# A change to a kernel

A Trainium2 kernel in Tile for eight cores. Each change is traced through the code before it is run; then its result is given, and at the end why.

## The inputs

From the reference program:

~~~python
D_MODEL = 2048
BATCH = 1
SEQ = 512
DEPTH = 1
CHUNK = 64
N_META = 16
D_RWKV = 1024
RWKV_HEAD = 64
N_RWKV_HEADS = D_RWKV // RWKV_HEAD
D_DECAY_LORA = 64
D_AAA_LORA = 64
D_CONV = 1024
CONV_GROUP = 64
CONV_WIDTH = 3
RMS_EPS = 1e-6
LNX_EPS = 64e-5
RW_COLS = 4 * D_RWKV + D_DECAY_LORA + D_AAA_LORA
CV_COLS = 4 * D_CONV
IN_COLS = RW_COLS + CV_COLS
D_MIX = D_RWKV + D_CONV
kernel_name = "hymba_rwkv7_shortconv_block"
_drawn_inputs = setup_float32
def setup_float32(seed: int = 0) -> dict:
    key = jax.random.key(0)
    ks = jax.random.split(key, 20)
    f32 = jnp.float32
    x = jax.random.normal(ks[0], (BATCH, SEQ, D_MODEL), f32)
    meta_tokens = jax.random.normal(ks[1], (N_META, D_MODEL), f32)
    norm_in_g = 1.0 + 0.05 * jax.random.normal(ks[2], (DEPTH, D_MODEL), f32)
    w_in = jax.random.normal(ks[3], (DEPTH, D_MODEL, IN_COLS), f32) * D_MODEL ** -0.5
    mu_shift = jax.random.uniform(ks[4], (DEPTH, RW_COLS), f32)
    w0 = jax.random.uniform(ks[5], (DEPTH, D_RWKV), f32, minval=-6.0, maxval=1.0)
    w_lora_up = jax.random.normal(ks[6], (DEPTH, D_DECAY_LORA, D_RWKV), f32) * D_DECAY_LORA ** -0.5
    a0 = 0.1 * jax.random.normal(ks[7], (DEPTH, D_RWKV), f32)
    a_lora_up = jax.random.normal(ks[8], (DEPTH, D_AAA_LORA, D_RWKV), f32) * D_AAA_LORA ** -0.5
    k_k = 0.85 + 0.05 * jax.random.normal(ks[9], (DEPTH, D_RWKV), f32)
    k_a = 1.0 + 0.05 * jax.random.normal(ks[10], (DEPTH, D_RWKV), f32)
    r_k = 0.1 * jax.random.normal(ks[11], (DEPTH, N_RWKV_HEADS, RWKV_HEAD), f32)
    lnx_g = 1.0 + 0.05 * jax.random.normal(ks[12], (DEPTH, D_RWKV), f32)
    lnx_b = 0.01 * jax.random.normal(ks[13], (DEPTH, D_RWKV), f32)
    conv_w = jax.random.normal(ks[14], (DEPTH, CONV_WIDTH, D_CONV), f32) * CONV_WIDTH ** -0.5
    w_out = jax.random.normal(ks[15], (DEPTH, D_MIX, D_MODEL), f32) * D_MIX ** -0.5
    norm_f_g = 1.0 + 0.05 * jax.random.normal(ks[16], (D_MODEL,), f32)
    return {"x": x, "meta_tokens": meta_tokens, "norm_in_g": norm_in_g, "w_in": w_in,
            "mu_shift": mu_shift, "w0": w0, "w_lora_up": w_lora_up, "a0": a0,
            "a_lora_up": a_lora_up, "k_k": k_k, "k_a": k_a, "r_k": r_k,
            "lnx_g": lnx_g, "lnx_b": lnx_b, "conv_w": conv_w, "w_out": w_out,
            "norm_f_g": norm_f_g}
def setup_float32(seed=0):
    import zlib
    import numpy as np
    out = dict(_drawn_inputs(seed))
    spreads = {}
    factors = {'w_lora_up': 3.754,
     'a0': 5.063,
     'k_k': 12.272,
     'k_a': 3.761,
     'lnx_g': 3.981,
     'lnx_b': 28.445}
    for name, (base, spread) in spreads.items():
        noise = np.random.default_rng([zlib.crc32(name.encode()), seed]).standard_normal(out[name].shape)
        drawn = base * np.exp(spread * noise) if base else spread * noise
        out[name] = __import__('jax').numpy.asarray(drawn.astype(out[name].dtype))
    for name, factor in factors.items():
        out[name] = (out[name] * factor).astype(out[name].dtype)
    return out
def setup_inputs():
    return {k: jnp.asarray(v).astype(jnp.bfloat16) for k, v in setup_float32(0).items()}
~~~

## The kernel

This version passes the check below. Parts that the changes do not touch are left out, as marked.

~~~python
import numpy as np
import ml_dtypes
from concourse import mybir
import concourse.bass as bass
from concourse.libnrt import PhysicalAddress, get_dma_mask_from_physical
SH = ("core_a", "core_b", "hbm")
GROUPS = [list(range(8))]
BF = mybir.dt.bfloat16
F32 = mybir.dt.float32
# ... lines 10 to 19 stand in the diff
    }
def _consts():
    c = {}
    i64 = np.zeros((128, 64)); cen = np.zeros((128, 64)); mn = np.zeros((128, 128)); mb = np.zeros((128, 64)); mi = np.zeros((128, 64))
    t = np.arange(64)
    for h in range(2):
        for s in range(64):
            p = 64 * h + s
            i64[p, s] = 1
            cen[p, :] = -1.0 / 64
            cen[p, s] += 1
            mn[p, :64] = -1.0 * (t < s); mn[p, 64:] = -1.0 * (s < t)
            mb[p] = s < t
            mi[p] = s <= t
    c["i64"] = i64; c["cen"] = cen; c["mn"] = mn; c["mb"] = mb; c["mi"] = mi
    bo = np.zeros((128, 128)); bo[:64, :64] = 1; bo[64:, 64:] = 1
    c["bones"] = bo; c["bmean"] = bo / 64
    off, cur = {}, 0
    for k, v in c.items():
# ... lines 39 to 54 stand in the diff
        pa = PhysicalAddress.from_phys(arm.pa.host_device_id * 8 + q, node_id=arm.node_id_4)
        if pa.to_logical() == node_base + r:
            return pa
def kernel(tc, ins, outs):
    nc = tc.nc
    V, S, P, T = nc.vector, nc.scalar, nc.gpsimd, nc.tensor
    pid = nc.partition_id()
    out = outs[0]
    x, meta, w_in = ins["x"][0], ins["meta_tokens"], ins["w_in"][0]
    cst, off = _consts()
    cdram = nc.inline_tensor(cst.astype(ml_dtypes.bfloat16), name="cst_tab")
    sdram = nc.inline_tensor(_select(), name="sel_tab")
    from contextlib import ExitStack
    with ExitStack() as es:
        sb = es.enter_context(tc.sbuf_pool(name="sb", bufs=1))
        wk = es.enter_context(tc.sbuf_pool(name="wk", bufs=2))
        pp = es.enter_context(tc.psum_pool(name="pp", bufs=2))
        pr = es.enter_context(tc.psum_pool(name="pr", bufs=1))
        es.enter_context(tc.manual_schedule(engines={mybir.EngineType.PE, mybir.EngineType.Activation, mybir.EngineType.DVE}))
        def tl(name, shape, dt=BF):
            return sb.tile(shape, dt, name=name)
        def pslot(name, shape, dt=F32):
            return pp.tile(shape, dt, name=name, tag="pp")
        def pbank(name, shape, tag, dt=F32):
            return pr.tile(shape, dt, name=name, tag=tag)
        def after(late, *early):
            for e in early:
                tc.add_manual_dep(late.ins, e.ins.name, mybir.DependencyInfo(mybir.DependencyClass.NoSync, mybir.DependencyReason.DATA), reason="order")
        LNEXP, EXPTANH = "natural_log_exp_and_others", "exp_and_others"
        def table(name, prev):
            i = S.preload_act_table_set(name)
            after(i, prev)
            return i
        S.preload_act_table_set(LNEXP)
# ... lines 89 to 99 stand in the diff
        C = {k: ct[:, o:o + n] for k, (o, n) in off.items()}
        dma = nc.sync.dma_start
# ... lines 102 to 108 stand in the diff
                wt[j] = wk.tile([128, 16, 128], BF, name=f"w_{j}", tag="w", bufs=5)
            if gate is not None:
                V.tensor_copy(wt[j][0:1, ks[0], 0:1], gate)
# ... lines 112 to 125 stand in the diff
        gdma(out=prow[9:10, :], in_=ins["r_k"][:].rearrange("a h n -> a (h n)"))
        gdma(out=prow[10:11, :], in_=ins["lnx_g"][:, :])
        gdma(out=prow[11:12, :], in_=ins["lnx_b"][:, :])
        gdma(out=prow[12:15, :], in_=ins["conv_w"][0])
        for j, nm in enumerate(["a0", "k_k", "k_a"]):
            gdma(out=prow[6 + j:7 + j, :], in_=ins[nm][:, :])
        lup = tl("lup", [128, 128])
        def late_loads():
            V.tensor_copy(ct[0:1, 0:1], zsb[0:1, 0:1])
            dma(out=ct[:], in_=cdram[:, :])
            loadw("r", zsb[0:1, 0:1], (0, 8))
            loadw("r", None, (8, 16))
            for j in ["gc", "g", "hc", "Cg", "Bg"]:
                loadw(j)
# ... lines 140 to 154 stand in the diff
            mix[b, hf] = tl(f"mix{b}{hf}", [128, 256])
# ... lines 156 to 164 stand in the diff
        epsb = tl("epsb", [128, 4], F32)
        V.memset(epsb[:, 0:1], 1e-6)
        V.memset(epsb[:, 1:2], 64e-5)
        V.memset(epsb[:, 2:3], 16.0 * float(np.log(2.0)))
        V.memset(epsb[:, 3:4], 2.0 ** -64)
        eps_in, eps_ln, b_kk, tiny = (epsb[:, j:j + 1] for j in range(4))
        smask = tl("smask", [128, L])
# ... lines 172 to 239 stand in the diff
                    return
                j, done = Fill.todo[0]
                if j == "Bg":
                    last(done)
                    continue
                if Fill.ps is None:
                    Fill.ps, Fill.k = pslot("psp", [128, 2, 512]), 0
# ... lines 247 to 277 stand in the diff
            V.scalar_tensor_tensor(p_[j][:, 16:L], in0=src[:, 1:513], scalar=mu1[:, mi:mi + 1], in1=t1[j][:, 16:L], op0=ALU.mult, op1=ALU.add)
        pad = {j: tl(f"pad_{j}", [128, 48 + L]) for j in ("v", "al", "be", "ka", "rho")}
        for j in ("v", "al", "be", "ka"):
            P.memset(pad[j][:, 0:48], 0.0)
        p_ = {j: tl(f"p_{j}", [128, L]) for j in ("k", "r", "g")}
        p_["v"] = pad["v"][:, 48:48 + L]
        kt, v_, r_, g_ = p_["k"], p_["v"], p_["r"], p_["g"]
        sq = tl("sq", [128, L]); rho = pad["rho"][:, 48:48 + L]; kp = tl("kp", [128, L]); rk1 = tl("rk1", [128, 512]); rr = tl("rr", [128, 512])
        tg = tl("tg", [128, 512]); sg = tl("sg", [128, 512])
        tgc = tl("tgc", [128, L]); sgc = tl("sgc", [128, L]); hc = tl("hc", [128, L]); u = tl("u", [128, L])
        marks = {}
        cc3 = [tl(f"cc{j}", [128, 512]) for j in range(3)]
        c1 = tl("c1", [128, 512]); c2 = tl("c2", [128, 512])
        def done_r(ps):
            Fill.late.append((lambda: shift0f("r", ps, 0), lambda: shift1f("r", ps, 0)))
            Fill.late.append((None, products))
        def products():
            V.tensor_tensor(rho[:, 16:L], in0=r_[:, 16:L], in1=Pb[:, 17:L + 1], op=ALU.mult)
            S.activation(rr[:], r_[:, 16:L], AF.Copy, scale=col(9))
            P.tensor_tensor(rk1[:], in0=rr[:], in1=kp[:, 16:L], op=ALU.mult)
        def done_g(ps):
            Fill.late.append((lambda: shift0f("g", ps, 3), lambda: shift1f("g", ps, 3)))
            Fill.late.append((None, gate0))
            Fill.late.append((None, gate))
        def gate0():
            marks["tg"] = S.activation(tg[:], g_[:, 16:L], AF.Tanh, scale=0.5)
        def gate():
            V.tensor_scalar(tg[:], tg[:], 0.5, 0.5, op0=ALU.mult, op1=ALU.add)
            V.tensor_tensor(sg[:], in0=tg[:], in1=g_[:, 16:L], op=ALU.mult)
        def flush():
            preflush()
            if Fill.late:
                post = Fill.late.pop(0)[1]
                Fill.pre = False
                post()
        def preflush():
            if Fill.late and not Fill.pre:
                Fill.pre = True
                if Fill.late[0][0]:
                    Fill.late[0][0]()
        def done_gc(ps):
            def tanh():
                after(S.activation(tgc[:, 16:L], ps, AF.Tanh, scale=0.5), pre4)
            def gated():
                V.scalar_tensor_tensor(sgc[:, 16:L], in0=tgc[:, 16:L], scalar=1.0, in1=ps, op0=ALU.add, op1=ALU.mult)
                last_loads()
            Fill.late += [(None, tanh), (None, gated)]
        def done_hc(ps):
            S.activation(hc[:, 14:L], ps, AF.Copy)
        def done_Cg(ps):
            for t0, t1 in ((14, 272), (272, L)):
                V.tensor_tensor(u[:, t0:t1], in0=hc[:, t0:t1], in1=ps[:, t0 - 14:t1 - 14], op=ALU.mult)
            for _ in conv(0):
                pass
        def conv(hf):
            o, t = slice(256 * hf, 256 * hf + 256), lambda d: slice(16 + 256 * hf - d, 272 + 256 * hf - d)
            S.activation(cc3[0][:, o], u[:, t(2)], AF.Copy, scale=cwh[:, 0:1])
            V.tensor_scalar(cc3[1][:, o], u[:, t(1)], cwh[:, 1:2], None, op0=ALU.mult)
            yield
            V.scalar_tensor_tensor(c1[:, o], in0=u[:, t(0)], scalar=cwh[:, 2:3], in1=cc3[1][:, o], op0=ALU.mult, op1=ALU.add)
            yield
# ... lines 339 to 349 stand in the diff
                norm2(1, c)
                for _ in c:
                    pass
        Fill.todo = [("r", done_r), ("gc", done_gc), ("g", done_g), ("hc", done_hc), ("Cg", done_Cg), ("Bg", done_Bg)]
        psk, psv = (pslot("psp", [128, 2, 512]) for _ in range(2))
# ... lines 355 to 361 stand in the diff
        mu1 = tl("mu1", [128, 5], F32)
        V.tensor_scalar(mu1[:], prm[:, 0:5], -1.0, 1.0, op0=ALU.mult, op1=ALU.add)
        hw = tl("hw", [128, 4], F32)
        V.tensor_scalar(hw[:], prm[:, 5:9], 0.5, None, op0=ALU.mult)
        ka1 = tl("ka1", [128, 1], F32)
        V.tensor_scalar(ka1[:], prm[:, 8:9], -0.5, 1.0, op0=ALU.mult, op1=ALU.add)
        kkh = tl("kkh", [128, 1], F32)
        V.tensor_scalar(kkh[:], prm[:, 7:8], 0.5, None, op0=ALU.mult)
        cwh = tl("cwh", [128, 3], F32)
        V.tensor_scalar(cwh[:], prm[:, 12:15], 0.5, None, op0=ALU.mult)
# ... lines 372 to 389 stand in the diff
        V.memset(Pb[:, 0:1], 1.0)
        kPe = tl("kPe", [128, L])
        aa = tl("aa", [128, L]); fk = tl("fk", [128, L]); kaP = tl("kaP", [128, L]); fkP = tl("fkP", [128, L])
        al, be, ka = (pad[j][:, 48:48 + L] for j in ("al", "be", "ka"))
        c5 = float(0.5 * np.exp(-0.5))
        span = ((0, 272), (272, L))
        pup = {}
        def lora(hf):
# ... lines 398 to 408 stand in the diff
            n2[hf] = pbank("n2", [128, span[hf][1] - span[hf][0]], ("a1", "b1")[hf])
            T.matmul(n2[hf][:], lhsT=bkk[:], rhs=sq[:, sl], start=True, stop=True)
        def kunit(hf):
            sl = slice(*span[hf])
            after(S.activation(n2s[:, sl], n2[hf][:], AF.Ln, scale=float(2.0 ** 32), bias=tiny), pre2)
            i = S.activation(ri[:, sl], n2s[:, sl], AF.Exp, scale=-0.5, bias=b_kk)
            V.scalar_tensor_tensor(kr[:, sl], in0=ri[:, sl], scalar=1e12, in1=kt[:, sl], op0=ALU.min, op1=ALU.mult)
            return i
        def decay0(hf, E):
            sl = slice(*span[hf])
            E.tensor_scalar(lw[:, sl], th[:, sl], -c5, -c5, op0=ALU.mult, op1=ALU.add)
        def decay1(hf):
            sl = slice(*span[hf])
            V.tensor_tensor_scan(cum[:, sl], smask[:, sl], lw[:, sl], 0.0, op0=ALU.mult, op1=ALU.add)
        def incontext(hf, E):
            sl = slice(*span[hf])
            E.tensor_scalar(aa[:, sl], tha[:, sl], kkh[:], kkh[:], op0=ALU.mult, op1=ALU.add)
            E.tensor_scalar(fk[:, sl], tha[:, sl], hw[:, 3:4], ka1[:], op0=ALU.mult, op1=ALU.add)
        def powers(hf):
            t0, t1 = span[hf]
            sl = slice(t0, t1)
            S.activation(Pb[:, 1 + t0:1 + t1], cum[:, sl], AF.Exp)
            S.activation(Pn[:, sl], cum[:, sl], AF.Exp, scale=-1.0)
            cs, c0, cn = (slice(16, 272, 64), 0, 5) if hf == 0 else (slice(272, L, 64), 5, 4)
            marks["exp"] = S.activation(PC[:, c0:c0 + cn], cum[:, 15 + 64 * c0:t1:64], AF.Exp)
            V.tensor_scalar(kPe[:, sl], Pb[:, sl], col(7), None, op0=ALU.mult)
            V.tensor_copy(kPe[:, cs], col(7).to_broadcast([128, 4]))
            E = (V, P)[hf]
            E.tensor_tensor(kaP[:, sl], in0=aa[:, sl], in1=Pn[:, sl], op=ALU.mult)
            E.tensor_tensor(fkP[:, sl], in0=fk[:, sl], in1=Pn[:, sl], op=ALU.mult)
        def rates(hf):
            sl = slice(*span[hf])
# ... lines 441 to 452 stand in the diff
        decay0(0, V)
        decay1(0)
        lora_tanh(0, 1)
        lora(1)
        lora_tanh(1, 0)
        pre2 = table(LNEXP, lora_tanh(1, 1))
        incontext(0, P)
# ... lines 460 to 466 stand in the diff
        shift0("v", vv, 2)
        decay1(1)
        shift1("v", vv, 2)
        for hf in range(2):
            kunit(hf)
            powers(hf)
            rates(hf)
        pre4 = table(EXPTANH, marks["exp"])
        fill(16)
        hs = lambda h, n: slice(64 * h, 64 * h + n)
        class Grp:
            def __init__(g, gi, t0, n, c, tags):
                g.eff = 64 if gi else 16
                g.gi, g.t0, g.n, g.c, g.tags = gi, t0, n, c, tags
                g.ci = {0: 0, 1: 1, 2: 5}[gi]
                g.steps = 3 if gi == 2 else n
                g.rows = [hs(0, c), hs(1, c)] if c < 64 else [slice(0, 128)]
                if gi:
                    g.GT = tl(f"GT_{gi}", [128, n, 128])
                    P.memset(g.GT[:], 0.0)
            def t(g, q):
                return slice(48 + g.t0 + q * g.c, 48 + g.t0 + (q + 1) * g.c)
            def ps(g, nm, shape, w):
                return pr.tile(shape, F32, name=nm, tag=g.tags[w])
            def sbt(g, nm, shape, bufs=1):
                return wk.tile(shape, BF, name=f"{nm}_{g.gi}", bufs=bufs)
            def each(g, fn):
                for q in range(g.n):
                    for h in range(2):
                        fn(q, hs(h, g.c), hs(h, 64))
            def inverse(g):
                n, c = g.n, g.c
                pN = g.ps("pN", [128, 2, n, c], 0)
                def f(q, o, ch):
                    T.matmul(pN[o, 0, q], lhsT=pad["al"][ch, g.t(q)], rhs=pad["be"][ch, g.t(q)], start=True, stop=True)
                    T.matmul(pN[o, 1, q], lhsT=pad["be"][ch, g.t(q)], rhs=pad["al"][ch, g.t(q)], start=True, stop=True)
                g.each(f)
                PQ = g.sbt("PQ", [128, 2, n, c], 2)
                mn = C["mn"].rearrange("p (a b) -> p a b", a=2)
                for rw in g.rows:
                    m = rw.stop - rw.start
                    V.tensor_tensor(PQ[rw], in0=pN[rw], in1=mn[rw, :, 0:c].unsqueeze(2).to_broadcast([m, 2, n, c]), op=ALU.mult)
                pB = g.ps("pB", [128, 512], 1)
                pb_ = pB[:, 0:n * c].rearrange("p (a b) -> p a b", a=n); pk = pB[:, 256:256 + n * 64].rearrange("p (a b) -> p a b", a=n)
                def f(q, o, ch):
                    T.matmul(pb_[o, q], lhsT=pad["ka"][ch, g.t(q)], rhs=pad["al"][ch, g.t(q)], start=True, stop=True)
                    T.matmul(pk[o, q], lhsT=pad["ka"][ch, g.t(q)], rhs=C["i64"][ch, :], start=True, stop=True)
                g.each(f)
                g.B3 = g.sbt("B3", [128, n, c])
                R = g.sbt("R", [128, n, c], 2)
                g.tr = g.sbt("tr", [128, 4, n, 64])
                for rw in g.rows:
                    S.activation(g.tr[rw, 2], pk[rw], AF.Copy)
                for rw in g.rows:
                    m = rw.stop - rw.start
                    V.tensor_tensor(g.B3[rw], in0=pb_[rw], in1=C["mb"][rw, 0:c].unsqueeze(1).to_broadcast([m, n, c]), op=ALU.mult)
                    V.tensor_tensor(R[rw], in0=PQ[rw, 1], in1=C["i64"][rw, 0:c].unsqueeze(1).to_broadcast([m, n, c]), op=ALU.add)
                yield
                def square(PQ, m_):
                    kk = 2 if 2 * m_ < g.eff else 1
                    pn = g.ps("pn", [128, 2, n, c], 0)
                    def f(q, o, ch):
                        T.matmul(pn[o, 0, q], lhsT=PQ[o, 1, q], rhs=PQ[o, 0, q], start=True, stop=True)
                        if kk == 2:
                            T.matmul(pn[o, 1, q], lhsT=PQ[o, 0, q], rhs=PQ[o, 1, q], start=True, stop=True)
                    g.each(f)
                    Pm = g.sbt("PQ", [128, 2, n, c], 2)
                    for rw in g.rows:
                        S.activation(Pm[rw, 0:kk], pn[rw, 0:kk], AF.Copy)
                    return Pm
                PQ = square(PQ, 2)
                p4 = g.ps("p4", [128, 2, n, 64], 1)
                for w, src in enumerate(["al", "be"]):
                    g.each(lambda q, o, ch: T.matmul(p4[o, w, q], lhsT=pad[src][ch, g.t(q)], rhs=C["i64"][ch, :], start=True, stop=True))
                for rw in g.rows:
                    S.activation(g.tr[rw, 0:2], p4[rw], AF.Copy)
                yield
                m_ = 2
                while m_ < g.eff:
                    Pn_ = square(PQ, 2 * m_) if 2 * m_ < g.eff else None
                    pR = g.ps("pR", [128, n, c], 1)
                    g.each(lambda q, o, ch: T.matmul(pR[o, q], lhsT=PQ[o, 0, q], rhs=R[o, q], start=True, stop=True))
                    Rn = g.sbt("R", [128, n, c], 2)
                    for rw in g.rows:
                        V.tensor_tensor(Rn[rw], in0=pR[rw], in1=R[rw], op=ALU.add)
                    R, PQ = Rn, Pn_
                    m_ *= 2
                    yield
                g.R = R
            def values(g):
                n, c = g.n, g.c
                tv = g.ps("tv", [128, n, 64], 1)
                g.each(lambda q, o, ch: T.matmul(tv[o, q], lhsT=pad["v"][ch, g.t(q)], rhs=C["cen"][ch, :], start=True, stop=True))
                for rw in g.rows:
                    S.activation(g.tr[rw, 3], tv[rw], AF.Copy)
# ... lines 562 to 564 left out
                g.each(lambda q, o, ch: T.matmul(lv[o, q], lhsT=g.B3[o, q], rhs=g.tr[o, 3, q], start=True, stop=True))
                for rw in g.rows:
                    S.activation(LV[rw], lv[rw], AF.Copy)
                yield
                pw = g.ps("pw", [128, 2, n, 64], 0)
                def f(q, o, ch):
                    T.matmul(pw[o, 0, q], lhsT=g.R[o, q], rhs=g.tr[o, 0, q], start=True, stop=True)
                    T.matmul(pw[o, 1, q], lhsT=g.R[o, q], rhs=LV[o, q], start=True, stop=True)
                g.each(f)
                g.WU = g.sbt("WU", [128, 2, n, 64])
                for rw in g.rows:
                    S.activation(g.WU[rw], pw[rw], AF.Copy, scale=-1.0)
                yield
                if g.gi:
                    pg = g.ps("pg", [128, n, 64], 1)
                    g.each(lambda q, o, ch: T.matmul(pg[ch, q], lhsT=g.WU[o, 0, q], rhs=g.tr[o, 1, q], start=True, stop=True))
                    for h in range(2):
                        ch = hs(h, 64)
                        V.tensor_tensor(g.GT[ch, :, ch], in0=pg[ch], in1=C["i64"][ch, :].unsqueeze(1).to_broadcast([64, n, 64]), op=ALU.add)
                g.pS = g.ps("pS", [128, n, 64], 0)
                def f(q, o, ch):
                    if q == g.steps:
                        return
                    T.matmul(g.pS[ch, q], lhsT=g.tr[o, 2, q], rhs=g.tr[o, 3, q], start=True, stop=False)
                    T.matmul(g.pS[ch, q], lhsT=g.tr[o, 1, q], rhs=g.WU[o, 1, q], start=False, stop=True)
                g.each(f)
                g.Dp = wk.tile([128, n, 64], F32, name=f"Dp_{g.gi}", bufs=1)
                V.tensor_tensor(g.Dp[:, 0:g.steps], in0=g.pS[:, 0:g.steps], in1=PC[:, g.ci:g.ci + g.steps].unsqueeze(2).to_broadcast([128, g.steps, 64]), op=ALU.mult)
                yield
            def step(g, q, Sp):
                Sn = tl(f"S{g.ci + q}", [128, 64])
                if Sp is None:
                    V.tensor_copy(Sn[:], g.Dp[:, q])
                else:
                    pc = g.ps("pc", [128, 64], 0)
                    T.matmul(pc[:], lhsT=g.GT[:, q], rhs=Sp[:], start=True, stop=True)
                    V.scalar_tensor_tensor(Sn[:], in0=pc[:], scalar=PC[:, g.ci + q:g.ci + q + 1], in1=g.Dp[:, q], op0=ALU.mult, op1=ALU.add)
                return Sn
            def outputs(g):
                n, c = g.n, g.c
                pX = g.ps("pX", [128, 2, n, c], 1)
                def f(q, o, ch):
                    T.matmul(pX[o, 0, q], lhsT=pad["ka"][ch, g.t(q)], rhs=pad["rho"][ch, g.t(q)], start=True, stop=True)
                    T.matmul(pX[o, 1, q], lhsT=pad["be"][ch, g.t(q)], rhs=pad["rho"][ch, g.t(q)], start=True, stop=True)
                g.each(f)
                X = g.sbt("X", [128, 2, n, c])
                V.tensor_tensor(X[:], in0=pX[:], in1=C["mi"].unsqueeze(1).unsqueeze(1).to_broadcast([128, 2, n, c]), op=ALU.mult)
                yield
                pq = g.ps("pq", [128, n, c], 1)
                def f(q, o, ch):
                    T.matmul(pq[ch, q], lhsT=g.WU[o, 0, q], rhs=X[o, 1, q], start=True, stop=True)
                g.each(f)
                Q = g.sbt("Q", [128, n, c])
                V.tensor_tensor(Q[:], in0=pq[:], in1=rho[:, g.t0:g.t0 + n * c].rearrange("p (a b) -> p a b", a=n), op=ALU.add)
                yield
                g.py = g.ps("py", [128, n, c], 1)
                for q in range(n):
                    for h in range(2):
                        o, ch = hs(h, c), hs(h, 64)
                        T.matmul(g.py[ch, q], lhsT=g.tr[o, 3, q], rhs=X[o, 0, q], start=True, stop=False)
                        T.matmul(g.py[ch, q], lhsT=g.WU[o, 1, q], rhs=X[o, 1, q], start=False, stop=False)
                        T.matmul(g.py[ch, q], lhsT=states[g.ci + q - 1][ch], rhs=Q[ch, q], start=False, stop=True)
                sl = slice(256 * g.gi - 256, 256 * g.gi)
                S.activation(ysq[:, sl], g.py[:].rearrange("p a b -> p (a b)"), AF.Square)
                yield
        g0 = Grp(0, -48, 1, 64, ("a2", "b2")); g1 = Grp(1, 16, 4, 64, ("a1", "b1")); g2 = Grp(2, 272, 4, 64, ("a2", "b2"))
# ... lines 631 to 634 left out
        def bonus():
            pbn = pbank("pbn", [128, 512], "b1")
            T.matmul(pbn[:], lhsT=C["bones"], rhs=rk1[:], start=True, stop=True)
            V.tensor_tensor(bon[:], in0=pbn[:], in1=v_[:, 16:L], op=ALU.mult)
        yn = [tl(f"yn{i}", [128, 256]) for i in range(2)]
        rsb = [tl(f"rsb{i}", [128, 256]) for i in range(2)]
        def norm0(hf):
            pv = pbank("pv", [128, 256], ("a1", "a2")[hf])
            T.matmul(pv[:], lhsT=C["bmean"], rhs=ysq[:, 256 * hf:256 * hf + 256], start=True, stop=True)
            return pv
        def norm1(hf, pv):
            rst = wk.tile([128, 256], F32, name="rst")
            after(S.activation(rst[:], pv[:], AF.Ln, bias=eps_ln), marks["pre3"])
            S.activation(rsb[hf][:], rst[:], AF.Exp, scale=-0.5)
        def norm2(hf, between=iter(())):
# ... lines 650 to 653 left out
            V.scalar_tensor_tensor(y[:], in0=y[:], scalar=col(10), in1=bon[:, sl], op0=ALU.mult, op1=ALU.add)
            next(between, None)
            V.scalar_tensor_tensor(mix["r", hf][:], in0=y[:], scalar=col(11), in1=sg[:, sl], op0=ALU.add, op1=ALU.mult)
            gather(("r", hf), ag["r", hf][:], mix["r", hf][:])
# ... lines 658 to 664 left out
        for rnd in range(11):
            if rnd > 1 and Fill.ready:
                preflush()
            Fill.ready = True
            if rnd == 10:
                states.append(g0.step(0, None))
# ... lines 671 to 674 left out
        step = lambda: states.append(None if not (g := (g1 if len(states) < 5 else g2)) else g.step(len(states) - g.ci, states[-1]))
# ... lines 676 to 698 left out
        while Fill.late:
# ... lines 700 to 710 left out
        po = [pbank(f"po{i}", [128, 256], ("a1", "b1", "a2", "b2")[i])[:] for i in range(4)]
        def oproj(b, i):
            for r in range(8):
                T.matmul(po[i], lhsT=ag[b, i // 2][:, r, 128 * (i % 2):128 * (i % 2) + 128], rhs=wo[:, r + (8 if b == "c" else 0), :],
                         start=b == "r" and r == 0, stop=b == "c" and r == 7)
        def send(i):
            hh = wk.tile([128, 256], F32, name="hh")
            V.tensor_tensor(hh[:], in0=po[i], in1=xres[:, i, :], op=ALU.add)
            V.tensor_tensor(gbB[i][:, 0, 0:256], in0=hh[:], in1=gf[:], op=ALU.mult)
            S.activation(junk[:, i % 2, 0:256], hh[:], AF.Square, scale=D ** -0.5, accum_out=gbF[i][:, 0, 128:129])
            for arm in tc.SwitchCoreId([mybir.EngineType.Pool], n=128):
                me = arm.logical % 8
                dst = _peer(arm, 0)
                if me:
                    cc.remote_dma(gb[i][:, me, :], gb[i][:, 0, :], remote_sem=sem[i], pid=dst.pnc, routing_id=dst.rid,
                                  dma_engine_mask=get_dma_mask_from_physical(arm.pa.phys, dst.phys))
                else:
                    tot = sum(bin(get_dma_mask_from_physical(_peer(arm, r).phys, dst.phys)).count("1") for r in range(1, 8))
                    cc.wait_entry_barrier(synchronizes=[gb[i][:]])
                    cc.wait_inc(sem[i], tot, acquire=[gb[i][:]])
        s8 = [tl(f"s8{i}", [128, 1], F32) for i in range(4)]
        def total(i):
            S.activation(junk[:, 0, 0:8], gbF[i][:, :, 128], AF.Copy, accum_out=s8[i][:])
            S.activation(s8[i][:], s8[i][:], AF.Ln, bias=eps_in)
            S.activation(s8[i][:], s8[i][:], AF.Exp, scale=-0.5)
        def finish(i):
            ot = wk.tile([128, 8, 256], BF, name="ot", bufs=4)
            cuts = ((0, 8), (0, 4, 8), (0, 4, 8), (0, 2, 5, 8))[i]
            parts = list(zip(cuts, cuts[1:]))
            for a, b in parts:
                V.tensor_scalar(ot[:, a:b], gbB[i][:, a:b, 0:256], s8[i][:], None, op0=ALU.mult)
            for arm in tc.SwitchCoreId([mybir.EngineType.SP], n=128):
                if arm.logical % 8 == 0:
                    for a, b in parts:
                        dma(out=out[0, 128 * i:128 * i + 128, 256 * a:256 * b], in_=ot[:, a:b].rearrange("p a b -> p (a b)"))
# ... lines 746 to 763 left out
~~~

## The check

Each version is built for the chip and then run in the instruction-level simulator with its race detector on. The run must end, and the outputs must be finite and agree with the reference within bounds. A version can fail by a data race, a semaphore race, a deadlock, NaN or inf, wrong values, a read of memory that it has not written, or a refusal by the build. The simulator fills memory that was never written with NaN and refuses most reads of bytes that still belong to an earlier tile. Tile gives a tile its slot at its first write; tiles of one tag take their slots in the order in which the code first writes them, while other ready work may be reordered; a deadlock over slots is found when the kernel is built.

## Change 1, to the kernel above

~~~diff
--- before.py
+++ after.py
@@ -10,10 +10,10 @@
 AF = mybir.ActivationFunctionType
 ALU = mybir.AluOpType
 L, NM, D = 528, 16, 2048
-HL = 264
+OWN = 64
 def input_shard_spec():
     return {
-        "w0": (None, SH), "a0": (None, SH), "k_k": (None, SH), "k_a": (None, SH),
+        "x": (None, SH, None), "w0": (None, SH), "a0": (None, SH), "k_k": (None, SH), "k_a": (None, SH),
         "r_k": (None, SH, None), "lnx_g": (None, SH), "lnx_b": (None, SH),
         "conv_w": (None, None, SH), "w_lora_up": (None, None, SH), "a_lora_up": (None, None, SH),
         "w_out": (None, None, SH), "norm_f_g": (SH,),
@@ -39,16 +39,10 @@
         off[k] = (cur, v.shape[1]); cur += v.shape[1]
     return np.concatenate(list(c.values()), 1), off
 def _select():
-    s = np.zeros((8, 83, 67 + 32 + 1))
-    for r in range(8):
-        for c in range(67):
-            if r:
-                s[r, c, c] = 1
-            elif c:
-                s[r, c - 17 if c >= 17 else 66 + c, c] = 1
-        s[r, :32, 67:99] = np.eye(32)
-    s = s.reshape(8 * 83, 100)
-    return np.concatenate([s.astype(ml_dtypes.bfloat16).view(np.uint16), s[:, :67].astype(np.float32).view(np.uint16)], 1)
+    s = np.zeros((80, 80))
+    for c in range(80):
+        s[c - 16 if c >= 16 else 64 + c, c] = 1
+    return np.concatenate([s.astype(ml_dtypes.bfloat16).view(np.uint16), s.astype(np.float32).view(np.uint16), np.zeros((80, 16), np.uint16)], 1)
 def _peer(arm, r):
     node_base = arm.logical - arm.logical % 8
     for q in range(8):
@@ -89,11 +83,12 @@
         warm = tl("warm", [128, 256])
         V.memset(warm[:], 1.0)
         pwm = pslot("pwm", [128, 2, 512])
-        for i in range(19):
+        for i in range(13):
             T.matmul(pwm[:, i % 2, 0:256], lhsT=warm[:, 0:128], rhs=warm[:], start=True, stop=True)
-        xm = tl("xm", [83, D])
-        seld = tl("seld", [83, 234], mybir.dt.uint16)
-        sel, selF = seld[:].bitcast(BF), seld[:].bitcast(F32)[:, 50:117]
+        xm = tl("xm", [80, D])
+        seld = tl("seld", [80, 256], mybir.dt.uint16)
+        sel, selF = seld[:].bitcast(BF)[:, 0:80], seld[:].bitcast(F32)[:, 40:120]
+        eye16 = sel[0:16, 16:32]
         prg = tl("prg", [16, 128])
         prow = tl("prow", [16, 128])
         ct = tl("ct", [128, cst.shape[1]])
@@ -102,7 +97,7 @@
         wv = w_in.rearrange("(k p) c -> p k c", p=128)
         colbase = {"r": 0, "k": 1024, "v": 2048, "g": 3072, "Bg": 4224, "Cg": 5248, "hc": 6272, "gc": 7296}
         wt = {}
-        mine = tl("mine", [128, 16, 66]); zsb = tl("zsb", [128, 66]); mz = tl("mz", [128, 16, 67])
+        mine = tl("mine", [128, 16, OWN]); zsb = tl("zsb", [128, 66]); hm = tl("hm", [128, 16, 80])
         wlo = tl("wlo", [128, 256]); aglo = tl("aglo", [128, 8, 256])
         def loadw(j, gate=None, ks=(0, 16)):
             if j not in wt:
@@ -112,14 +107,14 @@
             dma(out=wt[j][:, ks[0]:ks[1]], in_=wv[:, ks[0]:ks[1], bass.ds(pid * 128 + colbase[j], 128)])
         sdma, gdma = S.dma_start, P.dma_start
         V.memset(prow[:], 0.0)
-        before = nc.s_assert_within(pid * 66 - ((pid + 7) >> 3) * 17, 0, 445, skip_runtime_bounds_check_because="66 r - 17 for r in 1..7, 0 for r = 0")
-        dma(out=xm[0:67, :], in_=x[bass.ds(before, 67), :])
-        sdma(out=xm[67:83, :], in_=meta[:, :])
+        sdma(out=xm[0:OWN, :], in_=x[:, :])
+        sdma(out=xm[OWN:80, :], in_=meta[:, :])
+        sdma(out=seld[:], in_=sdram[:, :])
         sdma(out=prg[:], in_=ins["norm_in_g"][0].rearrange("(k c) -> k c", c=128))
-        sdma(out=seld[:], in_=sdram[bass.ds(nc.scalar.partition_id() * 83, 83), :])
         dma(out=wlo[:].rearrange("p (j c) -> p j c", j=2), in_=w_in[bass.ds(pid * 256, 256), 4096:4224].rearrange("(j p) c -> p j c", p=128))
-        loadw("k")
+        loadw("k", None, (0, 8))
         loadw("v", None, (0, 8))
+        loadw("k", None, (8, 12))
         dma(out=prow[0:4, :], in_=ins["mu_shift"][0, 0:4096].rearrange("(j c) -> j c", j=4)[:, bass.ds(pid * 128, 128)])
         gdma(out=prow[4:5, :], in_=ins["mu_shift"][:, 4096:4224])
         gdma(out=prow[5:6, :], in_=ins["w0"][:, :])
@@ -140,15 +135,17 @@
         def last_loads():
             V.tensor_copy(wo[0:1, 0, 0:1], sgc[0:1, 16:17])
             V.tensor_copy(gf[0:1, 0:1], sgc[0:1, 16:17])
-            V.tensor_copy(xres[0:1, 0, 0:1], sgc[0:1, 16:17])
-            dma(out=xres[:], in_=x.rearrange("(i p) c -> p i c", p=128)[:, :, bass.ds(pid * 256, 256)])
+            inc = cc.remote_dma_broadcast_einops(xa[:], xm[0:OWN, :], remote_sem=sem["x"], rearrange="R p (S f) -> S p R f")
+            cc.wait_inc(sem["x"], inc, acquire=[xa[:]])
             dma(out=gf[:], in_=ins["norm_f_g"][:].unsqueeze(0).to_broadcast([128, 256]))
             dma(out=wo[:], in_=ins["w_out"][0].rearrange("(k p) c -> p k c", p=128))
+            for h in range(2):
+                dma(out=xres[64 * h:64 * h + 64], in_=xa[:, h:8:2, :])
         wo = tl("wo", [128, 16, 256])
-        xres = tl("xres", [128, 4, 256])
+        xres = tl("xres", [128, 4, 256]); xa = tl("xa", [OWN, 8, 256])
         gf = tl("gf", [128, 256])
-        agh = [tl(f"agh{j}", [128, 8, 4, 66]) for j in range(4)]
-        agz = tl("agz", [128, 8, 66])
+        agh = [tl(f"agh{j}", [128, 8, 4, OWN]) for j in range(4)]
+        agz = tl("agz", [128, 9, 66])
         mix, ag = {}, {}
         MK = [("c", 0), ("c", 1), ("r", 0), ("r", 1)]
         for b, hf in MK:
@@ -156,9 +153,9 @@
             ag[b, hf] = tl(f"ag{b}{hf}", [128, 8, 256])
         gb = [tl(f"gb{i}", [128, 8, 258], mybir.dt.uint16) for i in range(4)]
         gbB, gbF = [t[:].bitcast(BF) for t in gb], [t[:].bitcast(F32) for t in gb]
-        cc = es.enter_context(tc.collective(replica_groups=GROUPS, sems=14,
-                                            shared_outs=[aglo[:]] + [t[:] for t in agh] + [agz[:]] + [ag[k][:] for k in MK] + [t[:] for t in gb]))
-        sem = dict(zip(["lo", "h0", "h1", "h2", "h3", "z"] + MK + [0, 1, 2, 3], cc.sems))
+        cc = es.enter_context(tc.collective(replica_groups=GROUPS, sems=15,
+                                            shared_outs=[aglo[:]] + [t[:] for t in agh] + [agz[:], xa[:]] + [ag[k][:] for k in MK] + [t[:] for t in gb]))
+        sem = dict(zip(["lo", "h0", "h1", "h2", "h3", "z", "x"] + MK + [0, 1, 2, 3], cc.sems))
         def gather(key, dst, src):
             inc = cc.remote_dma_broadcast_einops(dst, src, remote_sem=sem[key], repeat="R p f -> S p R f")
             cc.wait_inc(sem[key], inc, acquire=[dst])
@@ -172,68 +169,66 @@
         P.memset(smask[:], 1.0)
         P.memset(smask[:, 0:1], 0.0)
         P.memset(smask[:, 16:L:64], 0.0)
-        ss = tl("ss", [83, 2], F32)
+        ss = tl("ss", [80, 2], F32)
         junk = tl("junk", [128, 2, 256])
         SA = 1088
-        sqA = tl("sqA", [83, SA]); sqD = tl("sqD", [83, D - SA])
+        sqA = tl("sqA", [80, SA]); sqD = tl("sqD", [80, D - SA])
         S.activation(sqA[:], xm[:, 0:SA], AF.Square, accum_out=ss[:, 0:1])
         V.scalar_tensor_tensor(sqD[:], in0=xm[:, SA:D], scalar=1.0, in1=xm[:, SA:D], op0=ALU.mult, op1=ALU.mult, accum_out=ss[:, 1:2])
         psg = pbank("psg", [128, 16], "b2", BF)
-        T.transpose(psg[:], prg[:], sel[0:16, 67:83])
+        T.transpose(psg[:], prg[:], eye16)
         gin = tl("gin", [128, 16], F32)
         V.tensor_copy(gin[:], psg[:])
         pt = []
         for j in range(4):
-            pt.append(pr.tile([128, 4, 67], F32, name="xp", tag=["a1", "b1", "a2", "b2"][j]))
+            pt.append(pr.tile([128, 4, 80], F32, name="xp", tag=["a1", "b1", "a2", "b2"][j]))
             for kk in range(4):
                 k = 4 * j + kk
-                T.matmul(pt[j][:, kk], lhsT=xm[:, 128 * k:128 * k + 128], rhs=sel[:, 0:67], start=True, stop=True)
-        prs = pslot("prs", [128, 67])
+                T.matmul(pt[j][:, kk], lhsT=xm[:, 128 * k:128 * k + 128], rhs=sel, start=True, stop=True)
+        prs = pslot("prs", [128, 80])
         for a in range(2):
-            T.matmul(prs[:], lhsT=ss[:, a:a + 1].to_broadcast([83, 128]), rhs=selF, start=a == 0, stop=a == 1)
-        rsB = tl("rsB", [128, 67], F32)
+            T.matmul(prs[:], lhsT=ss[:, a:a + 1].to_broadcast([80, 128]), rhs=selF, start=a == 0, stop=a == 1)
+        rsB = tl("rsB", [128, 80], F32)
         S.activation(rsB[:], prs[:], AF.Ln, scale=1.0 / D, bias=eps_in)
         rs_i = S.activation(rsB[:], rsB[:], AF.Exp, scale=-0.5)
         pre1 = table(EXPTANH, rs_i)
-        xg = tl("xg", [128, 16, 67], F32)
+        sdma(out=lup[0:64, :], in_=ins["w_lora_up"][0])
+        sdma(out=lup[64:128, :], in_=ins["a_lora_up"][0])
+        xg = tl("xg", [128, 16, 80], F32)
         def gain(j):
-            V.tensor_tensor(xg[:, 4 * j:4 * j + 4], in0=pt[j][:], in1=gin[:, 4 * j:4 * j + 4].unsqueeze(2).to_broadcast([128, 4, 67]), op=ALU.mult)
+            V.tensor_tensor(xg[:, 4 * j:4 * j + 4], in0=pt[j][:], in1=gin[:, 4 * j:4 * j + 4].unsqueeze(2).to_broadcast([128, 4, 80]), op=ALU.mult)
         gain(0)
         gain(1)
         for j in range(4):
-            V.tensor_tensor(mine[:, 4 * j:4 * j + 4], in0=xg[:, 4 * j:4 * j + 4, 1:67], in1=rsB[:, 1:67].unsqueeze(1).to_broadcast([128, 4, 66]), op=ALU.mult)
+            V.tensor_tensor(mine[:, 4 * j:4 * j + 4], in0=xg[:, 4 * j:4 * j + 4, 16:80], in1=rsB[:, 16:80].unsqueeze(1).to_broadcast([128, 4, OWN]), op=ALU.mult)
             if 0 < j < 3:
                 gain(j + 1)
             gather(f"h{j}", agh[j][:].rearrange("p r k t -> p r (k t)"), mine[:, 4 * j:4 * j + 4].rearrange("p k t -> p (k t)"))
-            V.tensor_scalar(mz[:, 4 * j:4 * j + 4, 0], xg[:, 4 * j:4 * j + 4, 0], rsB[:, 0:1], None, op0=ALU.mult)
+            V.tensor_tensor(hm[:, 4 * j:4 * j + 4, 0:16], in0=xg[:, 4 * j:4 * j + 4, 0:16], in1=rsB[:, 0:16].unsqueeze(1).to_broadcast([128, 4, 16]), op=ALU.mult)
             if j == 1:
                 gather("lo", aglo[:], wlo[:])
-                gdma(out=lup[0:64, :], in_=ins["w_lora_up"][0])
-                gdma(out=lup[64:128, :], in_=ins["a_lora_up"][0])
         for j in range(4):
-            V.tensor_copy(mz[:, 4 * j:4 * j + 4, 1:67], mine[:, 4 * j:4 * j + 4])
+            V.tensor_copy(hm[:, 4 * j:4 * j + 4, 16:80], mine[:, 4 * j:4 * j + 4])
+        loadw("v", hm[0:1, 15, 16:17], (8, 12))
+        loadw("k", hm[0:1, 15, 16:17], (12, 16))
         for i in range(4):
             V.memset(gbF[i], 0.0)
-            if i == 1:
-                loadw("v", mz[0:1, 15, 1:2], (8, 16))
         pwm = pslot("pwm", [128, 2, 512])
-        for i in range(32):
+        for i in range(34):
             T.matmul(pwm[:, i % 2, 0:256], lhsT=warm[:, 0:128], rhs=warm[:], start=True, stop=True)
-        h2 = lambda ap: ap.rearrange("p (a b) -> p a b", a=2)
         class Fill:
             todo, ps, k, late, pre, ready = [], None, 0, [], False, True
         def steps(ps, j, ks):
             for k in ks:
-                for a in range(2):
-                    T.matmul(ps[:, a, 0:HL].rearrange("p (r t) -> p r t", r=4), lhsT=wt[j][:, k, :], rhs=agh[k // 4][:, 4 * a:4 * a + 4, k % 4, :],
-                             start=k == 0, stop=k == 15)
-        first = {"r": 15, "g": 15, "gc": 16, "hc": 14, "Cg": 14, "Bg": 16}
+                part(ps, j, k, 8)
+        first = {"k": 0, "v": 0, "r": 15, "g": 15, "gc": 16, "hc": 14, "Cg": 14, "Bg": 16}
         def part(ps, j, k, hi):
             s, st, sp = first[j], k == 0, k == 15
-            T.matmul(ps[:, 1, 0:66 * (hi - 1)].rearrange("p (r t) -> p r t", t=66), lhsT=wt[j][:, k, :], rhs=agh[k // 4][:, 1:hi, k % 4, :], start=st, stop=sp)
-            T.matmul(ps[:, 0, 512 - 66 + s:512], lhsT=wt[j][:, k, :], rhs=agh[k // 4][:, 0, k % 4, s:66], start=st, stop=sp)
-        def flat(ps, j, hi):
-            return ps.rearrange("p a b -> p (a b)")[:, 512 - 66 + first[j]:512 + 66 * (hi - 1)]
+            T.matmul(ps[:, 1, 0:OWN * hi].rearrange("p (r t) -> p r t", t=OWN), lhsT=wt[j][:, k, :], rhs=agh[k // 4][:, 0:hi, k % 4, :], start=st, stop=sp)
+            if s < 16:
+                T.matmul(ps[:, 0, 496 + s:512], lhsT=wt[j][:, k, :], rhs=hm[:, k, s:16], start=st, stop=sp)
+        def flat(ps, j):
+            return ps.rearrange("p a b -> p (a b)")[:, 496 + first[j]:1024]
         def fill(n):
             for _ in range(n):
                 if not Fill.todo:
@@ -247,31 +242,28 @@
                 part(Fill.ps, j, Fill.k, 8)
                 Fill.k += 1
                 if Fill.k == 16:
-                    ps, Fill.ps = flat(Fill.ps[:], j, 8), None
+                    ps, Fill.ps = flat(Fill.ps[:], j), None
                     Fill.todo.pop(0)
                     Fill.ready = False
                     done(ps)
         def last(done):
             if Fill.ps is None:
-                Fill.ps, Fill.k = [pslot("psp", [128, 2, 512]), pslot("psp", [128, 512])], 0
+                Fill.ps, Fill.k = [pslot("psp", [128, 512]) for _ in range(2)], 0
             a, k = divmod(Fill.k, 16)
-            if a == 0:
-                part(Fill.ps[0], "Bg", k, 5)
-            else:
-                T.matmul(Fill.ps[1][:, 0:198].rearrange("p (r t) -> p r t", t=66), lhsT=wt["Bg"][:, k, :], rhs=agh[k // 4][:, 5:8, k % 4, :],
-                         start=k == 0, stop=k == 15)
+            T.matmul(Fill.ps[a][:, 0:256].rearrange("p (r t) -> p r t", t=OWN), lhsT=wt["Bg"][:, k, :], rhs=agh[k // 4][:, 4 * a:4 * a + 4, k % 4, :],
+                     start=k == 0, stop=k == 15)
             Fill.k += 1
             if k == 15:
-                done(flat(Fill.ps[0][:], "Bg", 5) if a == 0 else Fill.ps, a)
+                done(Fill.ps[a][:, 0:256], a)
             if Fill.k == 32:
                 Fill.todo.pop(0)
         t1 = {j: tl(f"t1_{j}", [128, L + 2]) for j in ("k", "v", "r", "g")}
         for j in ("k", "v"):
             P.memset(t1[j][:, 0:1], 0.0)
         def shift0(j, src, mi):
-            return S.activation(h2(t1[j][:, 1:L + 1]), src, AF.Copy, scale=col(mi))
+            return S.activation(t1[j][:, 1:L + 1], src, AF.Copy, scale=col(mi))
         def shift1(j, src, mi):
-            V.scalar_tensor_tensor(h2(p_[j][:]), in0=src, scalar=mu1[:, mi:mi + 1], in1=h2(t1[j][:, 0:L]), op0=ALU.mult, op1=ALU.add)
+            V.scalar_tensor_tensor(p_[j][:], in0=src, scalar=mu1[:, mi:mi + 1], in1=t1[j][:, 0:L], op0=ALU.mult, op1=ALU.add)
         def shift0f(j, src, mi):
             S.activation(t1[j][:, 16:L + 1], src, AF.Copy, scale=col(mi))
         def shift1f(j, src, mi):
@@ -339,11 +331,7 @@
             V.tensor_tensor(c1[:, o], in0=c1[:, o], in1=cc3[0][:, o], op=ALU.add)
             V.tensor_tensor(c2[:, o], in0=c1[:, o], in1=sgc[:, t(0)], op=ALU.mult)
         def done_Bg(ps, a):
-            if a == 0:
-                V.tensor_tensor(mix["c", 0][:], in0=c2[:, 0:256], in1=ps[:, 0:256], op=ALU.mult)
-            else:
-                V.tensor_tensor(mix["c", 1][:, 0:58], in0=c2[:, 256:314], in1=flat(ps[0][:], "Bg", 5)[:, 256:314], op=ALU.mult)
-                V.tensor_tensor(mix["c", 1][:, 58:256], in0=c2[:, 314:512], in1=ps[1][:, 0:198], op=ALU.mult)
+            V.tensor_tensor(mix["c", a][:], in0=c2[:, 256 * a:256 * a + 256], in1=ps, op=ALU.mult)
             gather(("c", a), ag["c", a][:], mix["c", a][:])
             if a == 0:
                 c = conv(1)
@@ -355,7 +343,7 @@
         steps(psk, "k", range(0, 4))
         steps(psv, "v", range(0, 4))
         pst = pbank("pst", [128, 16], "b1", BF)
-        T.transpose(pst[:], prow[:], sel[0:16, 67:83])
+        T.transpose(pst[:], prow[:], eye16)
         prm = tl("prm", [128, 16], F32)
         V.tensor_copy(prm[:], pst[:])
         col = lambda j: prm[:, j:j + 1]
@@ -372,18 +360,25 @@
         bkk = tl("bkk", [128, 128]); kk2 = tl("kk2", [128, 1], F32)
         V.tensor_tensor(kk2[:], in0=prm[:, 7:8], in1=prm[:, 7:8], op=ALU.mult)
         steps(psk, "k", range(4, 8))
-        pz = pbank("pz", [128, 67], "a1")
+        pz = pbank("pz", [128, 80], "a1")
         for k in range(16):
-            T.matmul(pz[:], lhsT=aglo[:, k // 2, 128 * (k % 2):128 * (k % 2) + 128], rhs=mz[:, k], start=k == 0, stop=k == 15)
+            T.matmul(pz[:], lhsT=aglo[:, k // 2, 128 * (k % 2):128 * (k % 2) + 128], rhs=hm[:, k], start=k == 0, stop=k == 15)
         steps(psv, "v", range(4, 8))
-        tz = tl("tz", [128, 66])
-        S.activation(tz[:], pz[:, 0:66], AF.Copy, scale=col(4))
-        V.scalar_tensor_tensor(zsb[:], in0=pz[:, 1:67], scalar=mu1[:, 4:5], in1=tz[:], op0=ALU.mult, op1=ALU.add)
-        after(S.activation(zsb[0:64, :], zsb[0:64, :], AF.Tanh), pre1)
-        gather("z", agz[:], zsb[:])
+        tz = tl("tz", [128, 81])
+        V.memset(tz[:, 0:1], 0.0)
+        S.activation(tz[:, 1:81], pz[:], AF.Copy, scale=col(4))
+        V.scalar_tensor_tensor(zsb[:, 0:OWN], in0=pz[:, 16:80], scalar=mu1[:, 4:5], in1=tz[:, 16:80], op0=ALU.mult, op1=ALU.add)
+        V.tensor_scalar(zsb[:, 64:65], pz[:, 16:17], mu1[:, 4:5], None, op0=ALU.mult)
+        V.tensor_copy(zsb[:, 65:66], tz[:, 80:81])
+        after(S.activation(zsb[0:64, 0:OWN], zsb[0:64, 0:OWN], AF.Tanh), pre1)
+        gather("z", agz[:, 1:9], zsb[:])
+        V.scalar_tensor_tensor(agz[:, 0, 48:64], in0=pz[:, 0:16], scalar=mu1[:, 4:5], in1=tz[:, 0:16], op0=ALU.mult, op1=ALU.add)
+        V.tensor_copy(agz[:, 0, 65:66], tz[:, 16:17])
+        S.activation(agz[0:64, 0, 48:64], agz[0:64, 0, 48:64], AF.Tanh)
         late_loads()
-        steps(psk, "k", range(8, 14))
-        agzf = agz[:].rearrange("p r t -> p (r t)")
+        loadw("v", zsb[0:1, 0:1], (12, 16))
+        steps(psk, "k", range(8, 12))
+        steps(psv, "v", range(8, 12))
         th = tl("th", [128, L], F32); tha = tl("tha", [128, L])
         lw = tl("lw", [128, L], F32); cum = tl("cum", [128, L], F32)
         Pb = tl("Pb", [128, L + 2]); Pn = tl("Pn", [128, L]); PC = tl("PC", [128, 9], F32)
@@ -398,11 +393,13 @@
             t0, t1 = span[hf]
             for w, rows in enumerate((slice(0, 64), slice(64, 128))):
                 pup[hf, w] = pbank("pup", [128, t1 - t0], ("a1", "b1", "a2", "b2")[2 * hf + w])
-                T.matmul(pup[hf, w][:], lhsT=lup[rows, :], rhs=agzf[rows, t0:t1], start=True, stop=True)
+                if hf == 0:
+                    T.matmul(pup[hf, w][:, 0:16], lhsT=lup[rows, :], rhs=agz[rows, 0, 48:64], start=True, stop=True)
+                T.matmul(pup[hf, w][:, t1 - t0 - 256:t1 - t0].rearrange("p (r t) -> p r t", t=OWN), lhsT=lup[rows, :], rhs=agz[rows, 4 * hf + 1:4 * hf + 5, 0:OWN], start=True, stop=True)
         def lora_tanh(hf, w):
             return S.activation((th, tha)[w][:, slice(*span[hf])], pup[hf, w][:], AF.Tanh, scale=0.5, bias=hw[:, w:w + 1])
         ri = tl("ri", [128, L]); kr = tl("kr", [128, L])
-        n2s = tl("n2s", [128, L], F32)
+        n2s = th
         n2 = {}
         def knorm(hf):
             sl = slice(*span[hf])
@@ -441,12 +438,13 @@
             V.tensor_tensor(al[:, sl], in0=kr[:, sl], in1=kPe[:, sl], op=ALU.mult)
             V.tensor_tensor(be[:, sl], in0=kr[:, sl], in1=kaP[:, sl], op=ALU.mult)
             V.tensor_tensor(ka[:, sl], in0=kt[:, sl], in1=fkP[:, sl], op=ALU.mult)
-        steps(psk, "k", range(14, 16))
-        vk, vv = psk[:, :, 0:HL], psv[:, :, 0:HL]
+        steps(psk, "k", range(12, 16))
+        vk, vv = flat(psk[:], "k"), flat(psv[:], "v")
         shift0("k", vk, 1)
         shift1("k", vk, 1)
         V.tensor_tensor(sq[:], in0=kt[:], in1=kt[:], op=ALU.mult)
-        steps(psv, "v", range(8, 10))
+        V.tensor_tensor(agz[:, 1:9, 0], in0=agz[:, 1:9, 64], in1=agz[:, 0:8, 65], op=ALU.add)
+        after(S.activation(agz[0:64, 1:9, 0], agz[0:64, 1:9, 0], AF.Tanh), pre1)
         lora(0)
         V.tensor_scalar(bkk[:], C["bones"], kk2[:], None, op0=ALU.mult)
         lora_tanh(0, 0)
@@ -460,7 +458,7 @@
         decay0(1, P)
         incontext(1, P)
         P.tensor_tensor(kp[:], in0=kt[:], in1=fk[:], op=ALU.mult)
-        steps(psv, "v", range(10, 15))
+        steps(psv, "v", range(12, 15))
         knorm(0)
         knorm(1)
         steps(psv, "v", range(15, 16))
~~~

### Trace

**Step 1. Hunks in order.**
- `HL` becomes `OWN = 64`, and `x` is now sharded on its sequence axis.
- `_select` becomes an 80 x 80 permutation in bf16 and f32, plus 16 pad words. `xm` and `seld` have 80 rows; `eye16` is new.
- `mine` is [128,16,64]; `mz` becomes `hm` [128,16,80].
- Loads of x, meta, seld, k and v are split and moved. `lup` loads move to the ACT queue.
- `xres` is filled from the new shared tile `xa`, with key "x" and 15 semaphores.
- `agh` rows are 64 tokens; `agz` is [128,9,66].
- `xp`, `prs`, `rsB`, `xg` are 80 wide.
- `part`, `steps`, `flat`, `last`, `done_Bg`, `shift0/1` are re-indexed; `h2` is gone.
- The z path is rewritten with a boundary repair in `agz`; `lora` has split matmuls; `n2s = th`.
- k and v steps are interleaved differently.

**Step 2. Selection table.** Words per row: 80 + 160 + 16 = 256, matching `seld`. The f32 part starts at word 80, which is f32 index 40 and ends at 120: `[:, 40:120]` is exact. Column 0 picks row 64 (meta 0), column 15 row 79, column 16 row 0, column 79 row 63. `sel[0:16, 16:32]` has s[c-16,c]=1, an identity, so both transposes are right.

**Step 3. Norm.** `xm` rows 0:64 and 64:80 are both loaded. Each `xp` is 4*80*4 = 1280 B, inside one bank. `prs` has K=80, 80 columns, two f32 matmuls with start on a=0. `mine` takes 16:80 on both operands, width 64. `hm[...,0:16]` is written in the loop for j=0..3, and 16:80 by the four copies. All 80 columns exist before `pz` and before the gate `hm[0:1, 15, 16:17]`.

**Step 4. Projections.** For k=0, `part` writes bank 1 columns 0:512 from `agh[0][:, 0:8, 0, :]` (8*64=512) and, when s<16, bank 0 columns 496+s:512 from `hm[:,k,s:16]`. Each bank has its own start at k=0 and its own chain to k=15. `flat` widths: k,v give 528 = L; r,g give 513, matching `t1[:,16:L+1]` and `src[:,1:513]`; gc 512; hc and Cg 514, matching 14:L. Reading 496:1024 crosses two banks, which the Trainium skill's advanced-details page allows on this chip.

**Step 5. Bg.** `last` makes two one-bank tiles. a=0 uses ranks 0:4, a=1 uses 4:8, 256 columns each; `done_Bg` multiplies `c2[:,256a:256a+256]`. conv(1) runs at a=0, before a=1 needs it. Each half has its own slot, so the second start clears nothing live.

**Step 6. z values.** `tz[:,1+c] = mu*pz[c]`, `tz[:,0]=0`. `zsb[:,i] = mu1*pz[16+i] + mu*pz[15+i]`. For i=0 on rank r>0 that uses a meta neighbour: wrong? The repair writes `agz[:,1+r,0] = agz[:,1+r,64] + agz[:,r,65]`, where 64 carries mu1*pz[16] and 65 carries mu*pz[79] of rank r-1. For r=0, `agz[:,0,65]=tz[:,16]=mu*pz[15]`. The middle trip r=3 reads rank 2's last token. Tanh is then applied to rows 0:64 of column 0 only; columns 64 and 65 were sent untanhed since the first tanh covers `0:OWN`. Rank 7 lands in index 8, last. The values close.

**Step 7. Uninitialised bytes of `agz`.** Index 0 is read at 48:64 and 65 only; both are written. Indices 1:9 are filled whole, as `zsb` columns 0:64, 64 and 65 are all written before the gather. Local writes to index 0 are byte-disjoint from the incoming rows. The repair reads after `wait_inc(... acquire=[dst])` over 1:9.

**Step 8. `lora`.** hf=0: width 272, columns 0:16 from index 0, then 16:272 from indices 1:5. hf=1: width 256, start 0, indices 5:9. Two starts share a bank: the PSUM page of the Trainium skill says a start clears bits, not data, and the first group is already finished. Both use the same row group. `pz` in a1 has all its readers before `lora(0)`.

**Step 9. Tables and alias.** Both new tanh calls lie between `pre1` and `pre2` in manual ACT order. `n2s = th`: `decay0(0,V)` and `decay0(1,P)` read `th` in text before `kunit` writes it, and the write-after-read on Pool is tracked. No printed line reads `th` later.

**Step 10. Weight slots.** Tag "w" has 5: k, v, r, gc, g. hc needs k released, Cg needs v. `loadw("v", zsb..., (12, 16))` now stands after `late_loads()`, which already wrote the loads of hc, Cg and Bg on the same SP queue. Could Cg block the load that v's release needs? SP is not in `manual_schedule(engines={PE, Activation, DVE})`. The v load is no first write and is ready once `zsb` exists, so it may go ahead of transfers that still lack a slot. The gating copy sits on DVE, before anything needing Cg. No cycle follows. Coverage: k 0-8, 8-12, 12-16; v 0-8, 8-12, 12-16; each range is written before its steps.

**Step 11. Residual exchange.** Rank R sends its columns split by S; `xa[p,R,f]` = x[64R+p, 256S+f]. `xres[64h+p,i]` needs row 128i+64h+p, so R=2i+h, which is `xa[:, h:8:2, :]`: 4 entries each. Semaphores: 7 + 4 + 4 = 15. `xm` is never rewritten, and `xa` is in `shared_outs`. The removed gating copy on `xres` left no wait that depends on it.

**Step 12. Space, in bytes.** Growth: hm +416, xa +4096, agz +160, agh -512, mine -64, xg +832, rsB, tz and seld +96, n2s -2112: +2912. Printed `sb` tiles come to about 147584, and `ysq` and `bon` (declarations left out) about 2048 if bf16. `wk`: w 20480, groups 19456 + 2048, rst 2048, hh 2048, ot 16384: 62464. The total is about 212096 against about 208 KiB. It is close, and the sum takes `y` in the left-out lines to be one of the `yn` tiles. The alias of `n2s` recovers 2112 B, without which it would not fit. Those lines are left out, so no overflow is shown.

**Step 13. Leftover names.** `h2`, `HL`, `mz`, `agzf` and the three-argument `flat` have no printed use left.

**Step 14. Weighing.** No printed line gives a wrong index, a lost wait or an unwritten read. The riskiest access is the neighbour read `agz[:, 0:8, 65]`, closed by the copy `V.tensor_copy(agz[:, 0, 65:66], tz[:, 16:17])` and the z acquire over 1:9. Remaining risks are the tight SBUF total and the v load behind slot-starved loads. The forecast is a pass.

Verdict before the run: it passes the check (chance of passing: 76 in 100).

### Result

The version deadlocked.

~~~text
concourse.bass_interp.DeadlockException: Deadlock detected!
Tile w_Cg_431 (needed by I-432, InstDMACopy from kernel.py::107) is waiting for a slot of tag 'w' of pool 'wk' (bufs=5); all of that tag's slots are held by w_g_427, w_gc_425, w_hc_429, w_r_421, w_v_150.
If the tiles on a line above must be live at the same time, raise bufs= for their tag or give some of them another tag.
Core 0, ins I-434, InstDMACopy from kernel.py::107 deadlocked waiting for instruction I-432, InstDMACopy from kernel.py::107 to start in instruction I-434
Core 0, ins I-436, InstDMACopy from kernel.py::107 deadlocked waiting for instruction I-434, InstDMACopy from kernel.py::107 to start in instruction I-436
Core 0, ins I-505, InstMatmult from kernel.py::227 deadlocked waiting for instruction I-436, InstDMACopy from kernel.py::107 to complete in instruction I-505
Core 0, ins I-506, InstMatmult from kernel.py::229 deadlocked waiting for instruction I-436, InstDMACopy from kernel.py::107 to complete in instruction I-506
Core 0, ins I-506, InstMatmult from kernel.py::229 deadlocked waiting for instruction I-505, InstMatmult from kernel.py::227 to start in instruction I-506
Core 0, ins I-507, InstMatmult from kernel.py::227 deadlocked waiting for instruction I-436, InstDMACopy from kernel.py::107 to complete in instruction I-507
Core 0, ins I-507, InstMatmult from kernel.py::227 deadlocked waiting for instruction I-505, InstMatmult from kernel.py::227 to start in instruction I-507
Core 0, ins I-507, InstMatmult from kernel.py::227 deadlocked waiting for instruction I-506, InstMatmult from kernel.py::229 to start in instruction I-507
Core 0, ins I-508, InstMatmult from kernel.py::229 deadlocked waiting for instruction I-436, InstDMACopy from kernel.py::107 to complete in instruction I-508
Core 0, ins I-508, InstMatmult from kernel.py::229 deadlocked waiting for instruction I-507, InstMatmult from concourse/kernel
~~~

## Trying a fix

Step 10 asked the right question and answered it wrongly. The message gives Cg's load as I-432, short of a slot of tag "w": g, gc, hc, r and v hold all five. I-434, by text order Bg's load, waits for I-432 to start, and I-436, the `(12, 16)` load of v, waits for I-434 to start. I-505, a matmul of `part`, waits for I-436 to complete. k has given its slot to hc, so Cg needs v's slot, which is free only after the v steps 12 to 15. Those need I-436: a cycle. The line that set it off is `loadw("v", zsb[0:1, 0:1], (12, 16))` after `late_loads()`. The repair must put this load ahead of every load that needs a released slot. Moving it above the call does so and keeps its gate and the split. The message is cut after I-508.

~~~diff
--- before.py
+++ after.py
@@ -376,6 +376,6 @@
         V.tensor_copy(agz[:, 0, 65:66], tz[:, 16:17])
         S.activation(agz[0:64, 0, 48:64], agz[0:64, 0, 48:64], AF.Tanh)
+        loadw("v", zsb[0:1, 0:1], (12, 16))
         late_loads()
-        loadw("v", zsb[0:1, 0:1], (12, 16))
         steps(psk, "k", range(8, 12))
         steps(psv, "v", range(8, 12))
~~~

All loads of k and v now stand before those of hc, Cg and Bg. k's release admits hc, v's admits Cg, and r's admits Bg, while the constants and r still load before any slot wait. No tile or byte is added. The gate still needs only `zsb`, which stands earlier. Remaining risk is a second fault hidden by the deadlock: the tight SBUF total, the boundary repair in `agz`, or the new exchange into `xa`. None shows in the printed lines. Chance of passing: 85 in 100.

The patched version passed the check.

The patched version passes, which confirms the order of loads as the fault; it was not run on a chip. The patch cures it and keeps the split load. It gives up only the place of v's last piece behind the constants and the loads that `late_loads()` writes. "The repair must put this load ahead of every load that needs a released slot" asks too much: hc needs k's slot, and k's steps do not need this piece. By the printed order, a place inside `late_loads` just before Cg's load would also break the cycle; it was not tried.

## Why change 1 failed

The deciding rule comes from the "to start" edges of the message: these loads on the SP queue start in written order, even when one of them waits for a slot. Before the change, `loadw("v", mz[0:1, 15, 1:2], (8, 16))` stood before `late_loads()`, so no piece that v's release needed stood behind a load that needed v's slot.

On a chip. The build stops while the instructions are being ordered, so no program exists and nothing reaches a chip.

The trace in hindsight. The forecast was wrong. Step 10 failed. It asked the right question, "Could Cg block the load that v's release needs?", and had the right slots. It closed with "so it may go ahead of transfers that still lack a slot". One ground was that SP is absent from `manual_schedule(engines={PE, Activation, DVE})`, and that absence does not show that a load will pass others. The other was that the piece is no first write and is ready once `zsb` exists, but by the message I-436 also waits for I-434 to start. Its "No cycle follows" is therefore false. The check's own text lets other ready work be reordered, but does not promise that a load will pass earlier-written loads of the same queue.

Its remark that the gating copy sits on DVE does not touch the cycle, which runs through the DMA order. The printed order was enough to make this the main risk: Cg and Bg inside `late_loads()`, the v load after it, and five slots with v still unread for k = 12 to 15.

Step 14 kept the point only as a remaining risk and wrongly ranked the neighbour read in `agz` above it. The growth in step 12 recounts to 2912 bytes. No space refusal occurred, and the patched version passes with the same tiles.

To carry over. When a tile is loaded in pieces and a piece moves behind loads of later tiles of the same tag on one DMA queue, count the slots. If a load in front needs a slot that is released only after this piece has been read, this tile's own slot or another's, the build can deadlock; an engine's absence from `manual_schedule` does not show that the piece will be moved ahead.
